# A change to a kernel

A Trainium2 kernel in raw Bass. Each change is traced through the code before it is run; then its result is given, and at the end why.

## The inputs

From the reference program:

~~~python
D_MODEL = 1024
BATCH = 1
SEQ = 512
DEPTH = 1
HG_HEADS = 8
HG_HEAD_DIM = 128
HG_WIDTH = HG_HEADS * HG_HEAD_DIM
HG_CHUNK = 64
LRU_WIDTH = D_MODEL
LRU_HEADS = 8
LRU_HEAD_DIM = LRU_WIDTH // LRU_HEADS
LRU_CONV = 4
LRU_C = 8.0
CONV_WIDTH = D_MODEL
CONV_KERNEL = 31
N_BRANCH = 3
D_FF = 2816
MIX_COLS = (4 * HG_WIDTH) + (2 * LRU_WIDTH) + (2 * CONV_WIDTH) + (N_BRANCH * D_MODEL)
_first_inputs = first_inputs
_narrow_inputs = first_inputs
GRID_W = 64
CTX_LEN = 256
A_HEADS = 8
A_HEAD_DIM = 64
D_A = A_HEADS * A_HEAD_DIM
LORA_W = 64
LORA_A = 64
LORA_G = 128
B_HEADS = 8
B_HEAD_DIM = 64
D_B = B_HEADS * B_HEAD_DIM
WIN_H = 8
WIN_W = 16
N_EXPERTS = 16
N_GROUPS = 4
EXPERTS_PER_GROUP = N_EXPERTS // N_GROUPS
TOP_K = 2
D_EXPERT = 512
RMS_EPS = 1e-6
GN_EPS = 64e-5
IN_SPLITS = (D_A, D_A, D_A, 2 * LORA_W, 2 * LORA_A, LORA_G, D_B, D_B, D_B, D_MODEL, D_MODEL)
IN_COLS = sum(IN_SPLITS)
IN_OFFSETS = tuple(int(o) for o in np.cumsum(IN_SPLITS)[:-1])
def setup_inputs(seed=0):
    out = dict(first_inputs(seed))
    for name, value in second_inputs(seed + 1).items():
        if name != "x":
            out[name + "_2"] = value
    return out
def setup_inputs(seed=0):
    import zlib
    import numpy as np
    out = dict(_drawn_inputs(seed))
    spreads = {}
    factors = {'cv_dw_b': 3.132,
     'cv_ln_g': 4.837,
     'cv_ln_b': 4.827,
     'ctx_2': 8.0,
     'c_ctx_2': 8.0,
     'mod_b_2': 8.0,
     'norm1_g_2': 8.0,
     'norm2_g_2': 37.686,
     'rw_w0_2': 43.512,
     'rw_w_lora_b_2': 64.0,
     'rw_a0_2': 64.0,
     'rw_a_lora_b_2': 64.0,
     'rw_k_k_2': 64.0,
     'rw_k_a_2': 64.0,
     'rw_r_k_2': 3.138,
     'rw_ln_g_2': 64.0,
     'rw_ln_b_2': 64.0,
     'na_q_g_2': 8.0,
     'na_k_g_2': 8.0,
     'na_rpb_2': 8.0,
     'proj_b_2': 7.306,
     'router_bias_2': 8.0}
    for name, (base, spread) in spreads.items():
        noise = np.random.default_rng([zlib.crc32(name.encode()), seed]).standard_normal(out[name].shape)
        drawn = base * np.exp(spread * noise) if base else spread * noise
        out[name] = jnp.asarray(drawn.astype(out[name].dtype))
    for name, factor in factors.items():
        out[name] = (out[name] * factor).astype(out[name].dtype)
    return out
~~~

## The kernel

This version passes the check below. Parts that the changes do not touch are left out, as marked.

~~~python
from contextlib import ExitStack
import numpy as np
import concourse.bass as bass
from concourse import mybir
ALU = mybir.AluOpType
ACT = mybir.ActivationFunctionType
AX = mybir.AxisListType
F32 = mybir.dt.float32
U32 = mybir.dt.uint32
F32R = mybir.dt.float32r
P = 128
T = 512
# ... lines 13 to 15 left out
DT = D // P
# ... lines 17 to 40 left out
PARTS = [("ffn1_in", 2 * FT), ("ffn1_out", FT), ("hq0", 3), ("hv0", 4), ("hv1", 4),
         ("hgrn", 3 * HEADS - 3), ("lru", 4 * DT), ("merge", 6 * DT),
         ("mix_out", DT), ("ffn2_in", 2 * FT), ("ffn2_out", FT), ("in2", 23), ("v2", 4),
         ("gates", 2 * DT), ("proj", DT), ("out2", DT)]
# ... lines 45 to 50 left out
SPLIT_AT = {}
_at = 0
for _n, _c in PARTS:
    if _n in ("ffn1_in", "ffn1_out", "hv0", "hq0", "hv1", "hgrn", "lru", "ffn2_in", "ffn2_out", "merge", "mix_out", "in2", "v2", "gates", "proj", "out2"):
        SPLIT_AT[_n] = _at
# ... lines 56 to 73 left out
def hybrid_block_kernel(nc, stream, par, x_t, mod_w, c_rows, vbias, gate_w, masks, ctx_t, rpb, router_w, lora, experts, spill, gates_dram, xs_dram, ys_dram, out):
    ctx = ExitStack()
    with ctx:
# ... lines 77 to 114 left out
        WHI = {"hv0": whi_h, "hq0": whi_h, "hv1": whi_h, "hgrn": whi_h, "lru": whi_h, "in2": whi2, "v2": whi2, "gates": whi2, "proj": whi3, "out2": whi3}
# ... lines 116 to 137 left out
        w_lo = sem("w_lo")
# ... lines 139 to 160 left out
        def split_lo(pool, part, j, i=0, per=0):
            s = (SLAB_AT[part] + j) % RING
            pool.wait_ge(w_hi, i * per + (SPLIT_AT[part] + j + 1))
            pool.tensor_tensor(ring_r[:, s, :, :], ring[:, s, :, :], f(WHI.get(part, whi)[:, s, :, :]), ALU.subtract).then_inc(w_lo, 1)
        def use_split(pe, part, j, i=0, per=0):
            s = (SLAB_AT[part] + j) % RING
            pe.wait_ge(w_lo, i * per + (SPLIT_AT[part] + j + 1))
# ... lines 168 to 402 left out
        def ffn_pool(pool, n):
            part = f"ffn{n + 1}_in"
            with pool.Fori(0, 3 * FT // 4) as i:
                for j in range(4):
                    split_lo(pool, part, j, i, 4)
            for j in range(3 * FT // 4 * 4, 3 * FT):
                split_lo(pool, part, j)
# ... lines 410 to 457 left out
        def hgrn_pool(pool):
# ... lines 459 to 464 left out
            for j in range(3):
                split_lo(pool, "hq0", j)
# ... lines 467 to 469 left out
            for g in range(2):
                for j in range(4):
                    split_lo(pool, f"hv{g}", j)
            for h in range(1, HEADS):
                for n in range(3):
                    split_lo(pool, *head_slab(h, n))
            for j in range(4):
                split_lo(pool, "lru", j)
# ... lines 478 to 779 left out
        def lru_pool(pool):
# ... lines 781 to 786 left out
            pool.wait_ge(w_lo, SPLIT_AT["merge"] + 4)
            for j in range(4, 6 * DT):
                split_lo(pool, "merge", j)
# ... lines 790 to 792 left out
            for j in range(DT):
                split_lo(pool, "mix_out", j)
# ... lines 795 to 894 left out
        def lru_dve(dve):
# ... lines 896 to 899 left out
            dve.wait_ge(w_lo, SPLIT_AT["lru"] + 4)
            def channels(j, last):
                own = lambda name: dve.wait_ge(s, lv.at(j, name))
                tap = lambda name, t: pv[:, bass.ds(j + (PAR_AT[name] + t * DT), 1)]
                ahead = (lambda n: split_lo(dve, "merge", n)) if last else (lambda n: split_lo(dve, "lru", 4 + n, j, 4))
# ... lines 905 to 1156 left out
        def block2_pool(pool):
# ... lines 1158 to 1162 left out
            for j in range(23):
                split_lo(pool, "in2", j)
            for j in range(4):
                split_lo(pool, "v2", j)
# ... lines 1167 to 1348 left out
        def na_pool(pool):
# ... lines 1350 to 1368 left out
            for n in range(GATES):
                split_lo(pool, "gates", n)
# ... lines 1371 to 2146 left out
        def rwkv_out_act(act):
# ... lines 2148 to 2152 left out
            act.wait_ge(xd.sem, xd.at(0, "cen"))
            act.activation(ysq, yrows, ACT.Square).then_inc(s, 1)
            act.wait_ge(xd.sem, xd.at(0, "var"))
            act.activation(gst[:, 2, :], gst[:, 1, :], ACT.Sqrt, bias=eps[:, 4:5], scale=1.0 / L).then_inc(s, 1)
            for q in range(4):
                act.wait_ge(xe.sem, xe.at(0, f"g{q}"))
                act.activation(gat[:, q, :], psum[:, q, :], ACT.Copy).then_inc(s, 1)
            for c in range(8):
                act.wait_ge(xe.sem, xe.at(0, f"t{c}"))
                act.activation(ya[:, :, c * L:(c + 1) * L], bd(psum[:, 6 + c % 2, 0:4 * L]), ACT.Copy).then_inc(s, 1)
                if c < 4:
                    act.wait_ge(xd.sem, xd.at(0, "b3"))
                    split_hi(act, "proj", c)
        def rwkv_out_dve(dve):
            s = xd.sem
            own = lambda n: dve.wait_ge(s, xd.at(0, n))
            dve.wait_ge(dve_s.sem, dve_s.end())
            dve.tensor_reduce(gst[:, 0, :], yrows, AX.X, ALU.add).then_inc(s, 1)
            own("sum")
            dve.tensor_scalar(gst[:, 0, :], gst[:, 0, :], 1.0 / L, None, ALU.mult).then_inc(s, 1)
            own("mu")
            dve.tensor_tensor(yrows, yrows, gst[:, 0, :].unsqueeze(2).to_broadcast([P, 32, L]), ALU.subtract).then_inc(s, 1)
            def weighted(q):
                dve.tensor_tensor(rk3[:, q % 2, :], Z[:, q, 0:T], Z[:, 4 + q, 0:T], ALU.mult).then_inc(s, 1)
                own(f"p{q}")
                dve.tensor_scalar(rk3[:, q % 2, :], rk3[:, q % 2, :], col("r_k", q), None, ALU.mult).then_inc(s, 1)
            def bonus(q):
                dve.wait_ge(xe.sem, xe.at(0, f"b{q}"))
                dve.tensor_tensor(bon[:, q, :], psum[:, 4 + q % 2, :], Z[:, 8 + q, 0:T], ALU.mult).then_inc(s, 1)
            weighted(0)
            weighted(1)
            dve.wait_ge(xa.sem, xa.at(0, "sq"))
            dve.tensor_reduce(gst[:, 1, :], ysq, AX.X, ALU.add).then_inc(s, 1)
            bonus(0)
            weighted(2)
            bonus(1)
            weighted(3)
            bonus(2)
            bonus(3)
            dve.wait_ge(xa.sem, xa.at(0, "std"))
            dve.reciprocal(gst[:, 3, :], gst[:, 2, :]).then_inc(s, 1)
            own("is")
            dve.wait_ge(xz, 2)
            for c in range(8):
                if c >= 2:
                    dve.wait_ge(xe.sem, xe.at(0, f"t{c - 2}"))
                for h in range(2):
                    r = slice(64 * h, 64 * h + 64)
                    dve.tensor_tensor(ybd[c % 2][r, :, 64 - 64 * h:128 - 64 * h], yacc[r, c, :, :], gst[r, 3, 4 * c:4 * c + 4].unsqueeze(2).to_broadcast([64, 4, L]),
                                      ALU.mult).then_inc(s, 1)
            split_lo(dve, "proj", 0)
            split_lo(dve, "proj", 1)
            dve.wait_ge(xa.sem, xa.at(0, "c7"))
            for q in range(4):
                dve.scalar_tensor_tensor(ya[:, q, :], ya[:, q, :], col("ln_g", q), bon[:, q, :], ALU.mult, ALU.add).then_inc(s, 1)
            split_lo(dve, "proj", 2)
            for q in range(4):
                own(f"f{q}")
                dve.scalar_tensor_tensor(ya[:, q, :], ya[:, q, :], col("ln_b", q), gat[:, q, :], ALU.add, ALU.mult).then_inc(ye.sem, 1)
        def rwkv_out_pool(pool):
            pool.wait_ge(dve_s.sem, dve_s.end())
            pool.dma_start(gate_a[:, :, :], gates_dram[:, 0::2, :]).then_inc(gates_in[0], 16)
            for n in range(2):
                pool.memset(ybd[n], 0.0).then_inc(xz, 1)
        merged2 = mem[:, 0:DT * T].rearrange("p (m t) -> p m t", t=T)
        gs = mem[:, DT * T:DT * T + 4 * T].rearrange("p (b s t) -> p b s t", b=2, s=2)
        m2d = Steps(sem("merge2_dve"), "a b s")
        reloaded = sem("reloaded")
        ybh = part_of_mem("ybh", 65 * T, [4, T])
        ybl = part_of_mem("ybl", N0, [4, T])
        yah = part_of_mem("yah", 40 * T, [4, T])
        yal = part_of_mem("yal", 15 * TA, [4, T])
        m2h = xn_r
        m2l = part_of_mem("m2l", 0, [DT, T])
        m2x_act = Steps(sem("merge2_x_hi"), "b0 b1 b2 b3 a0 a1 a2 a3")
        m2x_pool = Steps(sem("merge2_x_lo"), "b0 b1 b2 b3")
        m2y_dve = sem("merge2_y_lo")
        def merge2_pool(pool):
            for q in range(4):
                pool.wait_ge(m2x_act.sem, m2x_act.at(0, f"b{q}"))
# ... lines 2233 to 2240 stand in the diff
            pe.wait_ge(xe.sem, xe.end(1))
            pe.wait_ge(xa.sem, xa.at(0, "c7"))
            pe.wait_ge(m2x_pool.sem, m2x_pool.end(1))
            def branch(w, bank, b, high, low):
                for k in range(4):
                    ins = product(pe, psum[:, bank + b, :], w, 4 * b + k, high[:, k, :], low[:, k, :], k == 0, k == 3)
                return ins
            for m in range(4):
                branch(use_split(pe, "proj", m), 2 * m, 1, ybh, ybl)
            pe.wait_ge(m2y_dve, 4)
            for m in range(DT):
                bank = 2 * (m % 4)
                if m >= 4:
                    pe.wait_ge(m2d.sem, m2d.at(m - 4, "b"))
                w = use_split(pe, "proj", m)
                if m >= 4:
                    branch(w, bank, 1, ybh, ybl)
                branch(w, bank, 0, yah, yal).then_inc(slab_used, 1)
            pe.wait_ge(m2d.sem, m2d.end(8))
            for m in range(DT):
                w = use_split(pe, "out2", m)
                for k in range(DT):
                    if m == 0:
                        pe.wait_ge(x_lo, INPUT_AT["merged2"] + k + 1)
                    ins = product(pe, psum[:, m, :], w, k, m2h[:, k, :], m2l[:, k, :], k == 0, k == DT - 1)
                ins.then_inc(slab_used, 1)
                if m >= 2:
                    norm_sum(pe, 5, m - 2)
            norm_sum(pe, 5, DT - 2)
            norm_sum(pe, 5, DT - 1)
        def merge2_act(act):
            for q in range(4):
                act.wait_ge(ye.sem, q + 1)
                act.activation(yah[:, q, :], ya[:, q, :], ACT.Copy).then_inc(m2x_act.sem, 1)
            def high(m):
                act.wait_ge(m2d.sem, m2d.at(m, "s"))
                act.activation(m2h[:, m, :], merged2[:, m, :], ACT.Copy, scale=0.5).then_inc(x_hi, 1)
            def next_slab(j):
                if j < DT:
                    split_hi(act, "proj", j)
                else:
                    split_hi(act, "out2", j - DT)
            for m in range(DT):
                if m:
                    high(m - 1)
                next_slab(m + 4)
            high(DT - 1)
        def merge2_dve(dve):
            s = m2d.sem
            split_lo(dve, "proj", 3)
            for q in range(4):
                dve.wait_ge(m2x_act.sem, m2x_act.at(0, f"a{q}"))
                dve.tensor_tensor(yal[:, q, :], ya[:, q, :], f(yah[:, q, :]), ALU.subtract).then_inc(m2y_dve, 1)
            def low(m):
                dve.wait_ge(x_hi, INPUT_AT["merged2"] + m + 1)
                dve.scalar_tensor_tensor(m2l[:, m, :], merged2[:, m, :], 0.5, f(m2h[:, m, :]),
                                         ALU.mult, ALU.subtract).then_inc(x_lo, 1)
            for m in range(DT):
                if m == 0:
                    for b in range(2):
                        dve.wait_ge(gates_in[b], 16)
                dve.wait_ge(slab_used, SLAB_AT["proj"] + m + 1)
                if m >= 2:
                    dve.wait_ge(s, m2d.at(m - 2, "s"))
                for b, tanh in enumerate((gate_a, xn)):
                    dve.scalar_tensor_tensor(gs[:, m % 2, b, :], tanh[:, m, :], 1.0, psum[:, 2 * (m % 4) + b, :],
                                             ALU.add, ALU.mult).then_inc(s, 1)
                dve.wait_ge(s, m2d.at(m, "b"))
# ... lines 2309 to 2314 stand in the diff
                dve.wait_ge(slab_used, SLAB_AT["out2"] + m + 1)
                dve.scalar_tensor_tensor(resid[:, m, :], psum[:, m, :], modv[:, 2 * DT + m, 0:1], resid[:, m, :],
                                         ALU.mult, ALU.add).then_inc(resid_ready, 1)
                for j in FIRST_LO[m]:
                    dve.wait_ge(e_hi, j + 1)
                    dve.tensor_tensor(er_r[:, j, :], er[:, j, :], f(eh[:, j, :]), ALU.subtract).then_inc(e_lo_dve, 1)
        shared_at = lambda first, n: shared[:, first:first + n]
        rw = shared_at(0, 160)
        tri = shared_at(160, P)
        rt = [shared_at(288 + 64 * n, 64) for n in range(18)]
        oh2 = shared_at(1440, 128)
        ohx = shared_at(1568, 128)
        r16 = [shared_at(1696 + 16 * n, 16) for n in range(8)]
        cmp = shared_at(1824, 112)
        iotab = shared_at(1936, 8)
        eidf = shared_at(1944, 8)
        g8 = shared_at(1952, 8)
        s8 = shared_at(1960, 8)
        slot_i = sb("slot_i", [P, 8], U32)
        eid_i = sb("eid_i", [P, 8], U32)
        RS_ = 12
        ER0 = 21 * T
        er = part_of_mem("er", ER0, [RS_, D], F32)
        er_r = part_of_mem("er_r", ER0, [RS_, D])
        eh = part_of_mem("eh", ER0 + RS_ * D, [RS_, D])
        xt = part_of_mem("xt", 0, [4, D], F32)
        xs = part_of_mem("xs", 4 * D, [D], F32)[:, :]
        xbh = [part_of_mem(f"xbh{n}", 6 * D + 2 * n * D, [DT, P]) for n in range(2)]
        xbl = [part_of_mem(f"xbl{n}", 6 * D + (2 * n + 1) * D, [DT, P]) for n in range(2)]
        sig_t = nc.alloc_sbuf_tensor_at("sig_t", [P, T], F32, offset=place["ring"])
        hid_t = nc.alloc_sbuf_tensor_at("hid_t", [P, T], F32, offset=place["ring"] + 4 * T)
        hh = nc.alloc_sbuf_tensor_at("hh", [P, 4, P], F32R, offset=place["ring"] + 8 * T)
        hl = nc.alloc_sbuf_tensor_at("hl", [P, 4, P], F32R, offset=place["ring"] + 12 * T)
        y_t = nc.alloc_sbuf_tensor_at("y_t", [P, D], F32, offset=place["ring"] + 16 * T)
        yg = [part_of_mem("yg0", 0, [4, D], F32), xn[:, :, :].rearrange("p (t a) c -> p t (a c)", t=4)]
        router_in = sem("router_in")
        router_pe = sem("router_pe")
        logits_out = sem("router_logits")
        router_act = sem("router_act")
        rank_pe = sem("rank_pe")
        tri_ready = sem("tri_ready")
        xt_pe = sem("xt_pe")
        xt_ready = sem("xt_ready")
        scattered = sem("scattered")
        rs = Steps(sem("router_dve"), "lg den score sel hi lo top mid lo1 sec grp best eqg pick mxg ing pen mul msel "
                   + " cut ".join(f"mx{n} eq{n} w{n} pk{n} oh{n}" for n in range(2)) + " chosen cs sum inv gate "
                   + "e128 iob pos cnt o1 o2 o3 cum t16 base rel ge m1 m2 slot sm sv sx gm gv ec es em ei")
        e_in = [sem(f"e_in{r}") for r in range(RS_)]
        e_hi = sem("e_hi")
        e_lo_dve = sem("e_lo_dve")
        e_used = sem("e_used")
        xs_in = sem("xs_in")
        xT_done = sem("xT_done")
        xh_done = sem("xh_done")
        xl_done = sem("xl_done")
        sig_done = sem("sig_done")
        sg_done = sem("sg_done")
        h_done = sem("h_done")
        hT_done = sem("hT_done")
        hh_done = sem("hh_done")
        hl_done = sem("hl_done")
        y_out = sem("y_out")
        y_st = sem("y_st")
        y_in = [sem(f"y_in{t}") for t in range(4)]
        mix1 = sem("moe_mix1")
        mix2 = sem("moe_mix2")
        back_pe = sem("back_pe")
        out_ready = sem("out_ready")
        stored = sem("stored")
        LAST = NB - 1
        is_block = lambda b, n: isinstance(b, int) and b == n
        def first_slab(b):
            return b * 12 - 4
        def weight(kind, e, j):
            return experts[bass.ds(e * 12 + (j + 4 * kind), 1), :, :].rearrange("a p d -> p (a d)")
        def moe_sync(sp):
            sp.wait_ge(m2d.sem, m2d.end(8))
            for j in range(8):
                sp.dma_start(er[:, j, :], weight(j // 4, 0, j % 4)).then_inc(e_in[j], 16)
            def load(slot, src):
# ... lines 2395 to 2870 left out
def lay_out(inputs):
# ... lines 2872 to 2891 left out
    proj = np.concatenate([i["proj_a_2"][0], i["proj_b_2"][0]])
    parts.append(gates.transpose(1, 0, 2, 3, 4).reshape(-1, P, SLAB, P))
    parts.append(k_slabs(proj))
# ... lines 2895 to 2942 left out
~~~

## The check

Each version is built for the chip and then run in the instruction-level simulator with its race detector on. The run must end, and the outputs must be finite and agree with the reference within bounds. A version can fail by a data race, a semaphore race, a deadlock, NaN or inf, wrong values, a read of memory that it has not written, or a refusal by the build. The simulator fills memory that was never written with NaN and refuses most reads of bytes that still belong to an earlier tile.

## Change 1, to the kernel above

~~~diff
--- before.py
+++ after.py
@@ -2233,8 +2233,6 @@
                 pool.tensor_tensor(ybl[:, q, :], yb[:, q, :], f(ybh[:, q, :]), ALU.subtract).then_inc(m2x_pool.sem, 1)
             pool.wait_ge(ye.sem, 4)
             pool.dma_start(resid[:, :, :], spill).then_inc(reloaded, 16)
-            for j in range(4, DT):
-                split_lo(pool, "proj", j)
             for j in range(DT):
                 split_lo(pool, "out2", j)
         def merge2_pe(pe):
@@ -2309,6 +2307,8 @@
                 dve.tensor_tensor(merged2[:, m, :], gs[:, m % 2, 0, :], gs[:, m % 2, 1, :], ALU.add).then_inc(s, 1)
                 if m:
                     low(m - 1)
+                if m < 4:
+                    split_lo(dve, "proj", m + 4)
             low(DT - 1)
             dve.wait_ge(reloaded, 16)
             for m in range(DT):
~~~

### Trace

1. Hunk 1 removes from `merge2_pool` the loop `for j in range(4, DT): split_lo(pool, "proj", j)`. That drops four subtracts into `ring_r` slots, their waits on `w_hi`, and four increments of `w_lo`. The `out2` loop now directly follows the `resid` DMA on the Pool queue.
Hunk 2 adds, in `merge2_dve`, `if m < 4: split_lo(dve, "proj", m + 4)` after `low(m - 1)`. The same four subtracts, waits and increments of `w_lo` now come from VectorE, for slabs 4 to 7.

2. Operands of the moved split. They are `ring_r`, `ring` and the `whi3` slot, a `tensor_tensor` subtract in SBUF. `split_lo(dve, "proj", 3)` already has this form on VectorE, so engine and memory are legal. No space is added.

3. Can the new wait block VectorE for ever? At m=0 it waits for `w_hi` >= SPLIT_AT["proj"]+5, from ScalarE's `next_slab(4)`, which needs no merged output of m=0. If slab 4 reuses the slot of slab 0, it needs PE's `slab_used` for slab 0, and VectorE at m=0 has already waited for `SLAB_AT["proj"] + 1`. At m=1, ScalarE runs `high(0)` on "s" of 0, which is already issued by VectorE, then `next_slab(5)`. At m=3, `high(2)` needs "s" of 2, then `next_slab(7)`; slab 3's use was awaited by VectorE at the top of m=3. At m=4, VectorE waits for `slab_used` of slab 4, and PE needs "b" of 0 and the split of slab 4, both earlier on VectorE. No cycle shows. The load lines and `split_hi` are left out, so the slot condition is taken as the usual one of a freed slot.

4. Who increments `w_lo`, and in what order? Let B = SPLIT_AT["proj"]; out2 starts at B+8, eight proj slabs later. `use_split` waits only for a count: slab 7 is taken at `w_lo` >= B+8. Before the change, Pool's queue held proj 4..7 and then out2 0..7, so slab 7's increment preceded out2's slab 0. Now slab 7 is on VectorE and out2 slab 0 on Pool, with one shared counter.

5. Does anything hold Pool's out2 slab 0 until VectorE has split proj slab 7? Pool waits for `ye` 4, issues the DMA without waiting for it, then waits for `w_hi` >= B+9. That increment comes from ScalarE at m=4: `high(3)`, then `next_slab(8)`, which is `split_hi(act, "out2", 0)`. `high(3)` waits for `m2d.at(3, "s")`.
VectorE at m=3 issues: two products, the add that increments "s", `low(2)`, then `split_lo(dve, "proj", 7)`. The "s" increment therefore comes before slab 7's split. ScalarE and Pool can go on from "s" while VectorE is still in `low(2)` or the split.

6. Could the ring close it? PE's first loop uses proj 0..3 before any proj `slab_used`, so at least four slabs are live. With four slots, out2 0 replaces proj 4, which PE releases at its m=4. That PE step waits for `m2d.at(0, "b")` and the split of slab 4 (`w_lo` B+5), neither of which follows slab 7. A larger ring frees the slot sooner. So the printed lines give no path from slab 7's increment to Pool's.

7. What happens at the wait? With proj 0..6 counted, `w_lo` is B+7. Either VectorE's slab 7 or Pool's out2 0 brings it to B+8. PE at m=7 waits for `m2d.at(3, "b")`, older than "s" of 3, and then for B+8. It may thus be released by Pool's increment and read `ring_r` for slab 7 while VectorE is still writing it. The Trainium skill (the architecture overview) says engines run in parallel and are ordered only through semaphores, so VectorE's probable lead in time is not an order.

8. Are other pairs exposed? out2 1 follows `high(4)`, which needs "s" of 4, an add that VectorE issues after slab 7's split; the VectorE queue is strict FIFO, so this pair is ordered. proj 3 and proj 4 are now both on VectorE in order. Exactly one pair is loose: proj 7 against out2 0.

9. Remaining places: `low(m - 1)` and the `reloaded` wait are unchanged, and slab values do not depend on the engine that subtracts. On the likely timing the numbers would be right, since VectorE has one short op before its split while ScalarE has two and Pool one more.

10. Forecast: the build and the progress of the run should hold. The fault is the count on `w_lo`, where two unordered increments can meet PE's wait for B+8. That is a semaphore race. The unguarded read of slab 7's ring slot is its consequence and ranks second.

Verdict before the run: it fails with a semaphore race (chance of passing: 7 in 100).

### Result

The version failed with a semaphore race.

~~~text
SemaphoreRace: PE (I-17517) waits for semaphore $117 w_lo >= 303, which can be met by DVE (I-22594) (incremented it to 303) and also by Pool (I-1856) (incremented it to 304): on hardware the wait may pass after either.
~~~

## Trying a fix

Steps 4 to 8 found it. With `SPLIT_AT["proj"]` = 295, DVE's increment to 303 is `proj` slab 7 and Pool's to 304 is `out2` slab 0. PE's wait for 303 needs the second ordered after the first, which a Pool wait before the `out2` loop supplies.

~~~diff
--- before.py
+++ after.py
@@ -2234,4 +2234,5 @@
             pool.wait_ge(ye.sem, 4)
             pool.dma_start(resid[:, :, :], spill).then_inc(reloaded, 16)
+            pool.wait_ge(w_lo, SPLIT_AT["proj"] + DT)
             for j in range(DT):
                 split_lo(pool, "out2", j)
~~~

Every `out2` increment now follows the 303 that PE counts, so none can stand in for slab 7. The new Pool wait counts only earlier splits. VectorE reaches slab 7 after PE's uses of slabs 0 to 3 and ScalarE's high parts, none needing `out2`, and the `resid` DMA is issued before the wait, so no cycle shows. The left-out load conditions and a fault hidden behind this one are the remaining risk. Chance of passing: 93 in 100.

The patched version passed the check.

The pass confirms that one Pool wait ends the semaphore race while the four moved splits stay on VectorE; the patched version was not run on a chip. It cures the fault: `out2` slab 0 can no longer count ahead of `proj` slab 7. It gives up only the overlap of that Pool split with VectorE's `low(2)` and slab 7 split, since later `out2` slabs were already held. The order that the try asks for is not the only one: an `out2` increment ordered after PE's own wait for 303 would be safe too.

## Why change 1 failed

The deciding rule comes from the message: a wait for a count must not be open to two increments that nothing orders. An increment beyond the count is safe if it is ordered after the wait or after the increments that the wait counted. Before the change, Pool's own queue gave that order, with proj 4 to 7 ahead of out2. A chip is exposed too, by the rule that step 7 cites; the bad ordering itself was not run.

The trace in hindsight. The forecast was right. Steps 5 to 7 decided it: they show that Pool's out2 slab 0 is free to count before slab 7.

Steps 3 and 6 rested on left-out lines: the loads, the body of `split_hi` and the ring length. The result settles the doubt of step 6, as nothing ordered the two increments. The wrong read of step 7 is the same fault's consequence, and the patched version lacks it. Step 9's remark that the numbers would likely be right was not tested.

To carry over. When part of a series of increments on one counting semaphore moves to another engine, check at the seam that the next increment on the old engine is ordered after the last moved one, or after every wait that counts the moved one, since queue order no longer supplies that.
